# A change to a kernel

A Trainium2 kernel in raw Bass. Each change is traced through the code before it is run; then its result is given, and at the end why.

## The inputs

From the reference program:

~~~python
D_MODEL = 1024
BATCH = 1
SEQ = 256
DEPTH = 4
N_MIXERS = 3
N_RET_LAYERS = (DEPTH + 2) // 3
N_CONV_LAYERS = (DEPTH + 1) // 3
N_ATTN_LAYERS = DEPTH // 3
RET_QK_DIM = 256
RET_HEADS = D_MODEL // RET_QK_DIM
RET_V_DIM = 2 * RET_QK_DIM
RET_CHUNK = 128
RET_ROPE_BASE = 10000.0
RET_QK_WIDTH = RET_HEADS * RET_QK_DIM
RET_V_WIDTH = RET_HEADS * RET_V_DIM
RET_IN_WIDTH = 2 * RET_QK_WIDTH + 2 * RET_V_WIDTH
CONV_WIDTH = 31
CONV_PAD = (CONV_WIDTH - 1) // 2
ATTN_HEAD_DIM = 64
ATTN_HEADS = D_MODEL // ATTN_HEAD_DIM
DILATION_GROUPS = ((128, 1), (512, 4), (2048, 16))
N_ATTN_GROUPS = len(DILATION_GROUPS)
ATTN_IN_WIDTH = N_ATTN_GROUPS * 3 * ATTN_HEADS * ATTN_HEAD_DIM
ROPE_THETA = 500000.0
ROT_DIM = ATTN_HEAD_DIM // 4
FFN_HIDDEN = -(-8 * D_MODEL // (3 * 256)) * 256
RMS_EPS = 1e-6
LN_EPS = 1e-5
MASK_VALUE = -1e30
DEPTH_2 = 2
N_META = 16
EPS = 1e-6
A_HEADS = 4
A_WIDTH = D_MODEL
A_HEAD_DIM = A_WIDTH // A_HEADS
A_CHUNK = 64
B_WIDTH = D_MODEL
B_BLOCKS = 8
def setup_inputs(seed=0):
    out = dict(first_inputs(seed))
    for name, value in second_inputs(seed + 1).items():
        if name != "x":
            out[name + "_2"] = value
    return out
def setup_inputs(seed=0):
    import zlib
    import numpy as np
    out = dict(_drawn_inputs(seed))
    spreads = {}
    factors = {'mlstm_norm_2': 4.501,
     'lru_conv_b_2': 8.0,
     'lru_b_r_2': 200.0,
     'lru_b_i_2': 64.0,
     'c_lambda_2': 8.0,
     'c_subln_2': 20.739,
     'norm_mlp_2': 2.836,
     'lru_w_r_2': 3.277}
    for name, (base, spread) in spreads.items():
        noise = np.random.default_rng([zlib.crc32(name.encode()), seed]).standard_normal(out[name].shape)
        drawn = base * np.exp(spread * noise) if base else spread * noise
        out[name] = __import__('jax').numpy.asarray(drawn.astype(out[name].dtype))
    for name, factor in factors.items():
        out[name] = (out[name] * factor).astype(out[name].dtype)
    return out
~~~

## The kernel

This version passes the check below. Parts that the changes do not touch are left out, as marked.

~~~python
from contextlib import ExitStack
import math
import concourse.bass as bass
from concourse import mybir
import numpy as np
F32 = mybir.dt.float32
F32R = mybir.dt.float32r
ALU = mybir.AluOpType
ACT = mybir.ActivationFunctionType
AX = mybir.AxisListType.X
P = 128
D = 1024
DC = D // P
S1 = 256
# ... lines 15 to 17 left out
RMS_EPS, LN_EPS = 1e-6, 1e-5
RET_HEADS, RET_QK, RET_V = 4, 256, 512
FFN = 2816 // P
CONV_TAPS, CONV_PAD = 31, 15
# ... lines 22 to 27 stand in the diff
C_HEADS, C_QK = 8, 64
C_IN = 3 * DC
MLP = 32
LAMBDA_INIT = 0.8 - 0.6 * math.exp(-0.3)
# ... lines 32 to 50 left out
    for layer in range(DEPTH):
# ... lines 52 to 64 left out
    for ph, after in zip(seq, seq[1:] + [None]):
        ph.out0, ph.pair0, ph.sub0, ph.after = out, pair, sub, after
# ... lines 67 to 76 left out
def constants():
# ... lines 78 to 91 left out
    first["ret_cos"], first["ret_sin"] = np.cos(ang), np.sin(ang)
    inv = (np.float32(ROPE_THETA) ** (-np.arange(0, 16, 2, dtype=np.float32) / np.float32(16))).astype(np.float32)
    ang = (np.arange(S2, dtype=np.float32)[None, :] * inv[:, None]).astype(np.float32).astype(np.float64)
    cos, sin = np.ones((P, S2)), np.zeros((P, S2))
    for base in (0, 64):
        for i in range(16):
            cos[base + i], sin[base + i] = np.cos(ang[i % 8]), np.sin(ang[i % 8])
    first["rope_cos"], first["rope_sin"] = cos, sin
    first["rms_eps"], first["ln_eps"] = np.full((P, 1), RMS_EPS), np.full((P, 1), LN_EPS)
    first["one"] = np.ones((P, 1))
    n = np.arange(S1)
    m = np.arange(2)[:, None] * P + p[None, :]
    gap = n[None, None, :] - m[:, :, None]
# ... lines 105 to 119 stand in the diff
    second["causal_T"] = np.concatenate([np.where(r > pos, BIG, 0.0) for r in row], 1)
    second["causal"] = np.concatenate([np.where(pos > r, -BIG, 0.0) for r in row], 1)
    sel = np.zeros((P, A_HEADS * P))
    for h in range(A_HEADS):
        sel[h, h * P:(h + 1) * P] = 1.0
    second["sel"] = sel
    def packed(parts):
        where, at = {}, 0
        for name, a in parts.items():
            where[name] = (at, a.shape[1])
            at += a.shape[1]
        return np.ascontiguousarray(np.concatenate(list(parts.values()), 1), dtype=np.float32), where
# ... lines 132 to 145 left out
def build(nc, dram, out, const_at):
# ... lines 147 to 149 left out
    with ExitStack() as ctx:
# ... lines 151 to 154 left out
        def sem(name):
            return ctx.enter_context(nc.semaphore(name))
# ... lines 157 to 162 left out
        xt = sb("xn", [P, 4, S2])
# ... lines 164 to 173 left out
        rstd = sb("rstd", [P, S2])
# ... lines 175 to 182 left out
        PS = ctx.enter_context(nc.psum_tensor("acc", [P, 8, 512], F32))
# ... lines 184 to 188 left out
        proj1 = chunks(arena, 0, 48, S1)
# ... lines 190 to 199 left out
        def const(name):
            for buf, at in ((ca, at_a), (cb, at_b), (cb, at_c)):
                if name in at:
                    return buf[:, at[name][0]:at[name][0] + at[name][1]]
            raise KeyError(name)
        def param(name, c=0, n=1):
            return par[:, PARAM_AT[name] + c:PARAM_AT[name] + c + n]
        ident, mean, ones, swap = const("ident"), const("mean"), const("ones"), const("swap")
        rope_cos, rope_sin = const("rope_cos"), const("rope_sin")
        rms_eps, ln_eps, one = const("rms_eps"), const("ln_eps"), const("one")
        x_loaded = sem("x_loaded")
        consts_loaded = sem("consts_loaded")
        tables_loaded = sem("tables_loaded")
        consts2_loaded = sem("consts2_loaded")
        meta_loaded = sem("meta_loaded")
        weights_loaded = [sem(f"weights{s}_loaded") for s in range(SLOTS)]
        hi_ready = sem("hi_ready")
        split_ready = sem("split_ready")
        sub_multiplied = sem("sub_multiplied")
        square_summed = sem("square_summed")
        y_added = sem("y_added")
        y_squared = sem("y_squared")
        xt_ready, xh_ready, x_split = sem("xt_ready"), sem("xh_ready"), sem("x_split")
        part_ready, part_hi, part_lo = sem("part_ready"), sem("part_hi"), sem("part_lo")
        scaled = sem("post_scaled")
        out_evacuated = sem("out_evacuated")
        gate_ready = sem("gate_ready")
        pair_done = sem("pair_done")
        squares_ready = sem("squares_ready")
        sum_ready = sem("sum_ready")
        rstd_ready = sem("rstd_ready")
        x_ready = sem("x_ready")
        act_chain = sem("act_chain")
        dve_chain = sem("dve_chain")
        final_ready = sem("final_ready")
# ... lines 235 to 241 stand in the diff
        def evacuated(phase, n=None):
            return FREE_BANKS + phase.out0 + (phase.outs if n is None else n)
        def pairs_done(phase):
            return FREE_PAIRS + phase.pair0 + phase.units // 2
        def region(buf, at, *shape):
            n = int(np.prod(shape))
            v = buf[:, at:at + n]
            if len(shape) == 2:
                v = v.rearrange("p (a b) -> p a b", a=shape[0])
            return v
        def spread(row, n):
            return row.unsqueeze(1).to_broadcast((row.shape[0], n, row.shape[1]))
        ret_v = region(arena, 48 * S1, 2, 2048)
        ret_v_heads = ret_v.rearrange("p t (h d) -> p t h d", d=RET_V)
        ret_half = region(arena, 48 * S1, 4, 1024)
        ret_decay = region(arena, 64 * S1, RET_HEADS, 512)
        ret_p = region(arena, 72 * S1, 2, 512)
        ret_exp = region(arena, 72 * S1, 4, 512)
        ret_sq = region(arena, 76 * S1, 4, S1)
        ret_o = region(arena, 80 * S1, 4, S1)
        ret_hi = [proj1_r[:, 32 + n, :] for n in range(16)]
        ret_lo = [proj1_r[:, (2 * (n // 4) + n % 2) + (8 if n % 4 >= 2 else 0), :] for n in range(16)]
        lg = small[:, 0:16]
        conv_acc, conv_sq, conv_mix = (proj1[:, n * DC:(n + 1) * DC, :] for n in range(1, 4))
        conv_u = chunks(arena, 48 * S1, DC, S1 + 2 * CONV_PAD)
        conv_diag = region(arena, 57 * S1, 2 * PE_TAPS, P)
# ... lines 268 to 282 stand in the diff
        ab_v = region(arena, AB_IN * S2, 3, A_DIM)
        ab_row = region(arena, AB_IN * S2 + 3 * A_DIM, 10, S2)
        r_in, r_f, r_e, r_l, r_lf, r_F, r_a, r_m, r_en, r_sum = (ab_row[0:A_HEADS, i, :] for i in range(10))
        ab_raw = arena[:, AB_IN * S2 + 3 * A_DIM + (10 + 2 * DC) * S2:]
        ab_t = region(ab_raw, 0, 3, S2)
        ab_w = region(ab_raw, 3 * S2, 3, S2)
        ab_p = region(ab_raw, 6 * S2, 3, S2)
        ab_den = region(ab_raw, 9 * S2, 2, S2)
        ab_hh = region(ab_raw, 11 * S2, 2, S2)
        ab_sq = region(ab_raw, 13 * S2, 2, S2)
        ab_r = region(ab_raw, 15 * S2, 1, S2)[:, 0, :]
# ... lines 294 to 316 left out
        def sems(prefix, names):
            return {n: sem(prefix + n) for n in names.split()}
        ret_sem = sems("ret_", "lg_ready exponent_ready decay_ready half_rotated roped scores_ready p_ready "
                               "o_ready squares_ready sum_ready rstd_ready gated split")
        conv_sem = sems("conv_", "diag_ready taps_summed tapped folded acc_ready mean_ready centered squares_ready var_ready rstd_ready scaled mixed split")
        att_sem = sems("att_", "rotated roped v_staged v_turned v_ready scores_ready max_ready p_ready den_ready "
                               "p_turned pt_ready o_ready o_scaled o_turned mixed")
        ab_sem = sems("ab_", "gate_sums log_in log_ready rows_ready floor_in floor_ready turned cols_ready v_turned "
# ... lines 325 to 328 left out
        gates_split = sem("gate_weights_split")
        att_rounded, c_scaled, c_rounded = sem("att_rounded"), sem("c_output_scaled"), sem("c_output_rounded")
        c_sem = sems("c_", "lam_in lam_exp rotated roped v_staged v_turned v_ready scores_ready max_ready p_ready "
# ... lines 332 to 370 left out
        def _(pe):
# ... lines 372 to 414 left out
            def retention(j, layer):
# ... lines 416 to 419 left out
                def scores(hd):
                    acc = PS[:, 4 + hd % 2, :]
                    for kt in range(2):
                        for c in range(2):
                            last = nc.tensor.matmul(acc[:, kt * S1:(kt + 1) * S1],
                                                    proj1[:, 8 + 2 * hd + c, kt * P:(kt + 1) * P], proj1[:, 2 * hd + c, :],
                                                    start=(c == 0), stop=(c == 1))
                    last.then_inc(R["scores_ready"], 1)
                scores(0)
                for hd in range(RET_HEADS):
                    n = 4 * j + hd
                    pe.wait_ge(R["p_ready"], n + 1)
# ... lines 432 to 468 left out
            def conv(src, ready):
                C = conv_sem
# ... lines 471 to 501 left out
            def attention(src, ready):
# ... lines 503 to 505 left out
                def rotate(i, g):
                    pe.wait_ge(out_evacuated, i * NU + evacuated(phase, 2 * g + 2))
                    for w in range(2):
                        last = nc.tensor.matmul(PS[:, 2 + g, w * S1:(w + 1) * S1], swap, proj1[:, 2 * g + w, :], start=True, stop=True)
                    last.then_inc(A["rotated"], 1)
                def turn_v(i):
                    pe.wait_ge(out_evacuated, i * NU + evacuated(phase, 0))
                    pe.wait_ge(A["mixed"], i)
                    for g in range(3):
                        for kt in range(2):
# ... lines 516 to 546 stand in the diff
                    for it in range(2):
                        last = nc.tensor.transpose(PS[:, 7, S1 + it * P:S1 + (it + 1) * P], att_o[:, it, :], ident)
                    last.then_inc(A["o_turned"], 1)
                def turn(i, project, attend, ready=None):
                    for n in range(NU):
# ... lines 552 to 554 left out
                        if attend:
                            if n == 0:
                                turn_v(i)
                                scores(i, 0)
                            if n == 1:
                                scores(i, 1)
                            if 2 <= n <= 5:
# ... lines 562 to 574 stand in the diff
                    turn(i, True, True)
                turn(DC, False, True)
            def gates():
                pe.wait_ge(gates_split, 1)
                for k in range(DC):
                    pe.wait_ge(x_split, DC * (2 * DEPTH) + k + 1)
                    for gate in range(2):
                        cols = slice(gate * A_HEADS, (gate + 1) * A_HEADS)
# ... lines 583 to 585 left out
            def mlstm(src, ready):
# ... lines 587 to 589 left out
                def scores(hd):
                    pe.wait_ge(out_evacuated, evacuated(phase, hd * phase.body + 4))
                    if hd:
                        pe.wait_ge(A["h_ready"], hd)
                    else:
                        pe.wait_ge(A["floor_ready"], 1)
                    nc.tensor.matmul(PS[:, 2, 0:S2], sel[0:A_HEADS, hd * P:(hd + 1) * P], r_m, start=True, stop=True)\
                        .then_inc(A["run_ready"], 1)
                    for st, (t0, tl) in enumerate(TILES2):
                        for c in range(2):
                            last = nc.tensor.matmul(PS[0:tl, 3 + st, 0:S2], proj2[:, 8 + 2 * hd + c, t0:t0 + tl],
                                                    proj2[:, 2 * hd + c, :], start=(c == 0), stop=(c == 1))
                        last.then_inc(A["scores_ready"], 1)
# ... lines 603 to 610 left out
                def mix(hd):
                    pe.wait_ge(A["p_ready"], 3 * hd + 3)
# ... lines 613 to 627 left out
                for i in range(A_HEADS + 1):
                    for n in range(phase.body):
# ... lines 630 to 641 left out
                        elif n == 5:
# ... lines 643 to 646 left out
                            last.then_inc(A["turned"], 1)
# ... lines 648 to 659 left out
            def diff_attention(src, ready):
# ... lines 661 to 668 left out
                def scores(i, u, normed_before):
                    t0, tl = TILES2[u]
                    if u == 0:
                        pe.wait_ge(A["roped"], i)
                    if u == 2:
                        if normed_before:
                            pe.wait_ge(c_logged, i - 2)
                        pe.wait_ge(A["roped"], i)
                        pe.sem_inc(wait_taken, 1)
                    for e in range(2):
                        rows = slice(64 * e, 64 * e + 64)
                        acc = (PS[:, 2 + e, 0:P], PS[:, 2 + e, P:P + S1], PS[0:META, 4 + e, 0:S2])[u]
                        last = nc.tensor.matmul(acc, c_q[rows, t0:t0 + tl], c_k[rows, 0:t0 + tl], start=True, stop=True)
                    last.then_inc(A["scores_ready"], 1)
                def turn_p(i, u):
# ... lines 684 to 687 left out
                    for st in range(u + 1):
                        s0, sl = TILES2[st]
                        at = c_at[st] + t0
# ... lines 691 to 771 left out
                                  lambda k: (att_sem["mixed"], k + 2))
# ... lines 773 to 789 left out
                                  lambda k: (ab_sem["mixed"], k // 2 + 1) if k < DC else (lru_sem["done"], 1))
# ... lines 791 to 793 left out
                                  lambda k: (c_sem["mixed"], k + 1))
# ... lines 795 to 801 left out
        def _(act):
# ... lines 803 to 850 left out
                    act.wait_ge(ret_sem["roped"], 8 * j + 8)
# ... lines 852 to 880 left out
            def rms(n):
                step(nc.scalar.activation(lnv[:, 0:n], PS[:, 4, 0:n], ACT.Ln, bias=rms_eps))
                nc.scalar.activation(rstd[:, 0:n], lnv[:, 0:n], ACT.Exp, scale=-0.5).then_inc(rstd_ready, 1)
# ... lines 884 to 897 left out
            def round_normed(number, n):
                for c in range(DC):
                    act.wait_ge(xt_ready, DC * number + c + 1)
                    nc.scalar.activation(xn_hi[n][:, c, :], xt[:, c % 4, 0:n], ACT.Copy).then_inc(xh_ready, 1)
# ... lines 902 to 907 left out
            def decay():
                for hd in range(RET_HEADS):
                    act.wait_ge(ret_sem["exponent_ready"], 4 + hd + 1)
                    nc.scalar.activation(ret_decay[:, hd, :], ret_exp[:, hd, :], ACT.Exp).then_inc(ret_sem["decay_ready"], 1)
            def retention(j):
                R = ret_sem
                for hd in range(RET_HEADS):
# ... lines 915 to 923 left out
                    nc.scalar.activation(rstd[:, 0:S1], lnv[:, 0:S1], ACT.Exp, scale=-0.5).then_inc(R["rstd_ready"], 1)
            def conv_in(phase):
                C = conv_sem
                def unit(i, u):
                    q = u // 2
                    if u % 2 == 0:
                        wait_unit(phase, i, u)
                        nc.scalar.activation(silu[:, q, 0:S1], PS[:, u, 0:S1], ACT.Sigmoid,
                                             bias=param("conv_b_in", DC, DC)[:, bass.ds(i * 2 + q, 1)]).then_inc(gate_ready, 1)
# ... lines 933 to 939 left out
            def conv():
                C = conv_sem
# ... lines 942 to 944 left out
                step(nc.scalar.activation(lnv[:, 0:S1], PS[:, 7, 0:S1], ACT.Ln, bias=ln_eps))
                nc.scalar.activation(rstd[:, 0:S1], lnv[:, 0:S1], ACT.Exp, scale=-0.5).then_inc(C["rstd_ready"], 1)
                act.wait_ge(C["scaled"], 1)
                for c in range(DC):
                    nc.scalar.activation(conv_mix[:, c, :], conv_sq[:, c, :], ACT.Silu, bias=param("conv_ln_b", c),
                                         scale=param("conv_ln_g", c)).then_inc(C["mixed"], 1)
            def attention():
                A = att_sem
                phase = ph["att_in"]
# ... lines 954 to 966 stand in the diff
                                         scale=att_rden[:, u % 2:u % 2 + 1]).then_inc(A["o_scaled"], 1)
                def turn(i, project, attend, after=None):
                    for n in range(NU):
                        if project:
                            following = (phase, i, n + 1) if n + 1 < NU or after is None else (after, 0, 0)
                            split(*following)
# ... lines 973 to 980 stand in the diff
                            act.wait_ge(sub_multiplied, i * (NU * phase.sps) + multiplied(phase, n + 1))
                            if attend:
                                if n < 6:
                                    act.wait_ge(A["roped"], i * 3 + (n // 2 - 2))
                                else:
                                    act.wait_ge(A["v_turned"], i)
                            nc.scalar.activation(proj1[:, n, :], PS[:, n % 2, 0:S1], ACT.Copy).then_inc(out_evacuated, 1)
# ... lines 988 to 992 left out
            def mlstm_rows():
# ... lines 994 to 996 left out
                nc.scalar.activation(r_l, r_l, ACT.Ln, bias=one[0:A_HEADS, :]).then_inc(A["log_ready"], 1)
                act.wait_ge(A["floor_in"], 1)
                nc.scalar.activation(r_en, r_sum, ACT.Exp, scale=-1.0).then_inc(A["floor_ready"], 1)
            def mlstm():
                A = ab_sem
                phase = ph["ab_qkvo"]
                def weights(hd):
                    for st, (_, tl) in enumerate(TILES2):
                        act.wait_ge(A["shifted"], 3 * hd + st + 1)
                        nc.scalar.activation(ab_w[0:tl, st, :], ab_t[0:tl, st, :], ACT.Exp, bias=ab_col[0:tl, st, hd:hd + 1],
                                             scale=-1.0).then_inc(A["w_ready"], 1)
# ... lines 1008 to 1020 left out
                def factor(hd):
# ... lines 1022 to 1024 left out
                    nc.scalar.activation(ab_r, lnv[:, :], ACT.Exp, scale=-0.5).then_inc(A["rstd_ready"], 1)
                for i in range(A_HEADS + 1):
                    for n in range(phase.body):
# ... lines 1028 to 1045 left out
                        if i < A_HEADS:
# ... lines 1047 to 1050 left out
                            nc.scalar.activation(proj2[:, 8 * (n // 2) + 2 * i + n % 2, :], PS[:, n % 2, 0:S2],
                                                 ACT.Copy if n < 6 else ACT.Sigmoid).then_inc(out_evacuated, 1)
# ... lines 1053 to 1059 left out
            def lru_unit(i, u):
                L = lru_sem
                if u == 1:
                    act.wait_ge(L["loga_ready"], i + 1)
                    nc.scalar.activation(lru_a[:, i, :], lru_r[:, i, :], ACT.Exp)
                    nc.scalar.activation(lru_r[:, i, :], lru_r[:, i, :], ACT.Tanh, scale=-1.0).then_inc(L["a_ready"], 1)
                if u == 2:
                    act.wait_ge(L["gelu_in"], i + 1)
                    nc.scalar.activation(sq[:, 1, :], sq[:, 0, :], ACT.Tanh, scale=math.sqrt(2.0 / math.pi)).then_inc(L["gelu_ready"], 1)
# ... lines 1069 to 1078 left out
            def diff_attention():
# ... lines 1080 to 1090 left out
                def copy_p(i):
                    act.wait_ge(A["p_turned"], i * 3 - 3)
                    for st, (s0, sl) in enumerate(TILES2):
                        at = c_at[st]
                        last = nc.scalar.activation(c_pt[0:sl, st, s0:S2], PS[0:sl, 6, at + s0:at + S2], ACT.Copy)
                    last.then_inc(A["pt_ready"], 1)
# ... lines 1097 to 1143 left out
            for layer in range(DEPTH):
                if layer == 0:
                    step(nc.scalar.activation(lg, param("decay", 0, 16), ACT.Exp))
                    nc.scalar.activation(lg, lg, ACT.Ln, bias=one, scale=-1.0).then_inc(ret_sem["lg_ready"], 1)
# ... lines 1148 to 1181 left out
            for layer in range(2):
# ... lines 1183 to 1192 left out
                else:
                    act.wait_ge(c_sem["lam_in"], 1)
                    nc.scalar.activation(lam_s[:, 2:4], lam_s[:, 0:2], ACT.Exp).then_inc(c_sem["lam_exp"], 1)
# ... lines 1196 to 1203 left out
        def _(dve):
# ... lines 1205 to 1209 left out
            stt = nc.vector.scalar_tensor_tensor
            def split_part(phase, i, u, j):
# ... lines 1212 to 1215 left out
                nc.vector.tensor_tensor(w_lo[sub % phase.subs][:, 0:n, :], raw[slot][:, j * SUB:j * SUB + n, :],
                                        w_hi[sub % phase.subs][:, 0:n, :].bitcast(F32), ALU.subtract).then_inc(split_ready, 1)
# ... lines 1218 to 1220 left out
            def stream(phase, unit=None):
# ... lines 1222 to 1227 left out
                for u in range(phase.body):
                    if u + 1 < phase.body:
                        split(phase, turns - 1, u + 1)
                    elif phase.after:
                        split(phase.after, 0, 0)
                    if unit:
# ... lines 1234 to 1240 stand in the diff
                    nc.vector.tensor_tensor(xn_lo[n][:, c, :], xt[:, c % 4, 0:n], xn_hi[n][:, c, :].bitcast(F32), ALU.subtract)\
                        .then_inc(x_split, 1)
# ... lines 1243 to 1250 stand in the diff
                rest(DC - 1)
            def sum_squares(k, phase, n, unit=None):
                per = phase.body // phase.upo
                step(nc.vector.memset(ssum[:, 0:n], 0.0))
                def output(i, u):
# ... lines 1256 to 1262 left out
                    nc.vector.tensor_tensor(ssum[:, 0:n], ssum[:, 0:n], sq[:, o, 0:n], ALU.add).then_inc(y_added, 1)
                stream(phase, output)
            def post_norm(k, col):
                first = DC * post_index(k)
                dve.wait_ge(rstd_ready, k + 1)
                def update(c):
                    dve.wait_ge(scaled, first + c + 1)
                    nc.vector.tensor_tensor(x[:, c, :], x[:, c, :], y[:, c, 0:S1], ALU.add).then_inc(x_ready, 1)
# ... lines 1271 to 1285 left out
            def split_hidden(hi, lo, t, i, number, first):
                nc.vector.tensor_copy(hi, t).then_inc(part_hi, 1)
                dve.wait_ge(part_hi, i + (first + number + 1))
                nc.vector.tensor_tensor(lo, t, hi.bitcast(F32), ALU.subtract).then_inc(part_lo, 1)
# ... lines 1290 to 1321 left out
            def rotate(j, phase):
                R = ret_sem
                cos, sin = const("ret_cos"), const("ret_sin")
# ... lines 1325 to 1328 left out
                def begin(m, parity):
# ... lines 1330 to 1333 left out
                    nc.vector.tensor_tensor(t[:, 3, :], x1, sin, ALU.mult).then_inc(R["half_rotated"], 1)
                def end(m, parity):
                    x1, x2, t = parts(m, parity)
                    nc.vector.tensor_tensor(t[:, 2, :], x2, cos, ALU.mult).then_inc(R["half_rotated"], 1)
                    dve.wait_ge(R["half_rotated"], m * 2 + (16 * j + 2))
                    nc.vector.tensor_tensor(x1, t[:, 0, :], t[:, 1, :], ALU.subtract)
                    nc.vector.tensor_tensor(x2, t[:, 2, :], t[:, 3, :], ALU.add).then_inc(R["roped"], 1)
# ... lines 1341 to 1384 left out
            def conv():
                C = conv_sem
# ... lines 1387 to 1389 left out
                def product(i, q):
# ... lines 1391 to 1393 left out
                    stt(conv_u[:, i * 2 + q, CONV_PAD:CONV_PAD + S1], PS[:, u, 0:S1],
                        param("conv_b_in", 0, DC)[:, bass.ds(i * 2 + q, 1)], silu[:, q, 0:S1], ALU.add, ALU.mult).then_inc(pair_done, 1)
# ... lines 1396 to 1407 left out
                def fold(m, parity):
                    dve.wait_ge(C["tapped"], m * len(mine) + len(mine))
                    nc.vector.tensor_tensor(conv_acc[:, m, :], conv_acc[:, m, :], conv_odd[:, parity, :], ALU.add).then_inc(C["folded"], 1)
                def combine(m, parity):
                    dve.wait_ge(C["folded"], m + 1)
                    dve.wait_ge(C["taps_summed"], m + 3)
                    stt(conv_acc[:, m, :], PS[:, 4 + parity, 0:S1], param("conv_b_dw", 0, DC)[:, bass.ds(m, 1)], conv_acc[:, m, :],
                        ALU.add, ALU.add).then_inc(C["acc_ready"], 1)
# ... lines 1416 to 1442 left out
                nc.vector.tensor_tensor(conv_acc, conv_acc, spread(PS[:, 6, 0:S1], DC), ALU.subtract).then_inc(C["centered"], 1)
                softplus()
                dve.wait_ge(C["rstd_ready"], 1)
                nc.vector.tensor_tensor(conv_sq, conv_acc, spread(rstd[:, 0:S1], DC), ALU.mult).then_inc(C["scaled"], 1)
                for c in range(DC):
                    dve.wait_ge(C["mixed"], c + 1)
                    step(nc.vector.tensor_copy(conv_hi[:, c, :], conv_mix[:, c, :]))
                    nc.vector.tensor_tensor(conv_lo[:, c, :], conv_mix[:, c, :], conv_hi[:, c, :].bitcast(F32), ALU.subtract)\
                        .then_inc(C["split"], 1)
            def attention():
# ... lines 1453 to 1501 stand in the diff
                            following = (phase, i, n + 1) if n + 1 < NU or after is None else (after, 0, 0)
                            split(*following)
                        if attend:
                            if 3 <= n <= 6:
                                copy_p(i, n - 3)
                            if 1 <= n <= 4:
                                maxima(i, n - 1)
# ... lines 1509 to 1516 left out
                dve.sem_inc(A["mixed"], 1)
# ... lines 1518 to 1527 left out
            def mlstm_rows():
# ... lines 1529 to 1533 left out
                stt(r_e, r_f, -1.0, r_f, ALU.mult, ALU.min).then_inc(A["log_in"], 1)
# ... lines 1535 to 1540 left out
                nc.vector.tensor_tensor(r_sum, r_F, r_m, ALU.add).then_inc(A["floor_in"], 1)
                dve.wait_ge(A["floor_in"], 1)
                dve.sem_inc(A["rows_ready"], 1)
            def mlstm():
# ... lines 1545 to 1547 left out
                def columns():
                    dve.wait_ge(A["turned"], 1)
# ... lines 1550 to 1559 left out
                def weights(hd):
                    for st, (_, tl) in enumerate(TILES2):
                        dve.wait_ge(A["scores_ready"], 3 * hd + st + 1)
                        dve.wait_ge(A["w_ready"], 3 * hd + st + 1)
                        stt(ab_p[0:tl, st, :], PS[0:tl, 3 + st, 0:S2], A_DIM ** -0.5, ab_w[0:tl, st, :], ALU.mult, ALU.mult)\
                            .then_inc(A["p_ready"], 1)
# ... lines 1566 to 1575 left out
                def take(hd):
# ... lines 1577 to 1582 left out
                    nc.vector.tensor_tensor(lo, ab_hh, hi.bitcast(F32), ALU.subtract).then_inc(A["mixed"], 1)
                    dve.wait_ge(A["mixed"], hd + 1)
# ... lines 1585 to 1693 left out
            def diff_attention():
# ... lines 1695 to 1698 left out
                def rope(i):
# ... lines 1700 to 1703 left out
                    nc.vector.tensor_tensor(c_k, proj2[:, i + 7, :], rope_cos, ALU.mult).then_inc(c_rot, 1)
                    dve.wait_ge(c_rot, i)
                    nc.vector.tensor_tensor(c_q, c_q, c_t[:, 0, :], ALU.add)
                    nc.vector.tensor_tensor(c_k, c_k, c_t[:, 1, :], ALU.add).then_inc(A["roped"], 1)
                def maxima(i, u):
                    t0, tl = TILES2[u]
                    m = c_max[0:tl, u, :]
                    dve.wait_ge(A["scores_ready"], i * 3 + (max(u, 1) - 2))
# ... lines 1712 to 1718 left out
                    nc.vector.tensor_scalar(m[:, 2:4], m[:, 0:2], -0.125, None, ALU.mult).then_inc(A["max_ready"], 1)
                def weights(i, u):
# ... lines 1721 to 1724 left out
                    dve.wait_ge(A["p_ready"], i * 3 + (u - 5))
# ... lines 1726 to 1729 left out
                    stt(c_pd[0:tl, u, 0:n], p0, den[:, 0:1], p1, ALU.mult, ALU.add).then_inc(A["pd_ready"], 1)
                def take_o(i):
                    dve.wait_ge(A["rstd_ready"], i - 2)
                    stt(c_o, PS[:, 7, 0:S2], subln, c_r, ALU.mult, ALU.mult).then_inc(c_scaled, 1)
# ... lines 1734 to 1737 left out
                    nc.vector.tensor_tensor(c_lo[:, i - 3, :], c_o, c_hi[:, i - 3, :].bitcast(F32), ALU.subtract).then_inc(A["mixed"], 1)
# ... lines 1739 to 1772 left out
            def final_norm():
                dve.wait_ge(rstd_ready, 21)
                for c in range(DC):
                    stt(y[:, c, :], h[:, c, :], param("norm_final", c), rstd[:, :], ALU.mult, ALU.mult).then_inc(final_ready, 1)
# ... lines 1777 to 1781 left out
            lam = param("lru_lambda", 0, DC)
            stt(lam_t[:, 0, :], lam, -1.0, lam, ALU.mult, ALU.min).then_inc(lru_sem["lam_ready"], 1)
            for layer in range(DEPTH):
                j = layer // 3
# ... lines 1786 to 1792 stand in the diff
                    stream(ph[f"ret_g{layer}"])
                    retention(j, layer)
                    sum_squares(4 * layer + 1, ph[f"ret_out{layer}"], S1)
                elif layer % 3 == 1:
# ... lines 1797 to 1802 left out
                pre_norm(4 * layer + 2, 2 * layer + 1, x, S1, "norm_w", (4 * layer + 2) * DC)
# ... lines 1804 to 1824 left out
def kernel(**inputs):
# ... lines 1826 to 1842 left out
    for layer in range(DEPTH):
# ... lines 1844 to 1855 left out
        else:
            u = units(a["attn_w_in"][0]).reshape(3, 3, DC, P, D)
            order = [(g, w) for g in range(3) for w in range(2)] + [(g, 2) for g in range(3)]
# ... lines 1859 to 1873 left out
    for layer in range(2):
# ... lines 1875 to 1902 left out
~~~

## The check

Each version is built for the chip and then run in the instruction-level simulator with its race detector on. The run must end, and the outputs must be finite and agree with the reference within bounds. A version can fail by a data race, a semaphore race, a deadlock, NaN or inf, wrong values, a read of memory that it has not written, or a refusal by the build. The simulator fills memory that was never written with NaN and refuses most reads of bytes that still belong to an earlier tile.

## Change 1, to the kernel above

~~~diff
--- before.py
+++ after.py
@@ -22,6 +22,7 @@
 PE_TAPS = 13
 GROUPS = ((128, 1), (512, 4), (2048, 16))
 ATT_IN = 3 * 3 * DC
+RESIDUES = 4
 A_HEADS, A_DIM = 4, 256
 AB_IN = 6 * DC
 LRU_TAPS, LRU_C = 4, 8.0
@@ -105,15 +106,16 @@
     first_b = {}
     first_b["after"] = np.concatenate([np.maximum(gap[t], 0) for t in range(2)], 1)
     first_b["before"] = np.concatenate([np.maximum(-gap[t], 0) for t in range(2)], 1)
+    order = np.arange(S1).reshape(S1 // RESIDUES, RESIDUES).T.reshape(-1)
     masks = []
     for it in range(2):
-        q = it * P + p[:, None]
-        k = np.arange(S1)[None, :]
-        for window, dil in GROUPS[:1] if it else GROUPS:
+        q = order[it * P + p][:, None]
+        for g, (window, dil) in enumerate(GROUPS):
+            k = (order if g == 0 else order[it * P:(it + 1) * P])[None, :]
             radius = window // (2 * dil)
             live = ((q - k) % dil == 0) & (np.abs(q // dil - k // dil) <= radius)
             masks.append(np.where(live, 0.0, -BIG))
-            assert dil == 1 or (live == ((q - k) % dil == 0)).all()
+            assert dil % RESIDUES == 0 or dil == 1
     first_b["att_mask"] = np.concatenate(masks, 1)
     pos = np.arange(S2)[None, :]
     row = [t0 + p[:, None] for t0, _ in TILES2]
@@ -235,7 +237,7 @@
         out_stored = sem("out_stored")
         wait_taken = sem("wait_taken")
         c_logged, c_rot, c_m1, c_d1, c_d2 = (sem("c_" + n) for n in ("logged", "rotation_parts", "maxima", "den_inverse", "scaled"))
-        att_rot, att_m1, att_m2 = (sem("att_" + n) for n in ("rotation_parts", "maxima", "maximum"))
+        att_rot, att_m1 = (sem("att_" + n) for n in ("rotation_parts", "maxima"))
         FREE_BANKS, FREE_PAIRS, FREE_SUBS = 4, 2, 4
         def multiplied(phase, units):
             return units * phase.sps + (FREE_SUBS + phase.sub0)
@@ -268,15 +270,19 @@
         conv_odd = region(arena, 70 * S1, 2, S1)
         conv_hi, conv_lo = proj1_r[:, 4 * DC:5 * DC, :], proj1_r[:, 5 * DC:6 * DC, :]
         att_raw = arena[:, 9 * S1:]
-        att_q = region(att_raw, 0, 3, S1)
-        att_k = region(att_raw, 768, 3, S1)
+        att_qk = region(att_raw, 0, 6, S1)
+        att_q, att_k = (att_qk.rearrange("p (g w) t -> p g w t", w=2)[:, :, w, :] for w in range(2))
         att_vn = region(att_raw, 2304, 6, P)
-        att_s = region(att_raw, 3072, 2, 768)
-        att_p = region(att_raw, 4608, 2, 768)
-        att_pt = region(att_raw, 6144, 2, 768)
+        att_s = region(att_raw, 3072, 2, 512)
+        att_p = region(att_raw, 4608, 2, 512)
+        att_pt = region(att_raw, 6144, 2, 512)
         att_o = region(att_raw, 7680, 2, P)
         att_t = region(att_raw, 7936, 6, S1)
         att_hi, att_lo = chunks(arena_r, 9 * S1 + 9728, DC, S1), chunks(arena_r, 9 * S1 + 9728 + DC * S1, DC, S1)
+        def by_residue(row):
+            return row.rearrange("p (j r) -> p r j", r=RESIDUES)
+        def in_residues(row):
+            return row.rearrange("p (r j) -> p r j", r=RESIDUES)
         att_max = small[:, 16:26].rearrange("p (u k) -> p u k", u=2)
         att_den = small[:, 26:28]
         att_rden = small[:, 28:30]
@@ -516,31 +522,33 @@
                             last = nc.tensor.transpose(PS[:, 6 + g // 2, (g % 2) * S1 + kt * P:(g % 2) * S1 + (kt + 1) * P],
                                                        proj1[:, 6 + g, kt * P:(kt + 1) * P], ident)
                     last.then_inc(A["v_turned"], 1)
-                def scores(i, u):
-                    e, it = u // 2, u % 2
-                    rows = slice(64 * e, 64 * e + 64)
-                    if u == 0:
+                def scores(i, it):
+                    if it == 0:
                         pe.wait_ge(A["roped"], i * 3)
-                    for g in range(3):
-                        last = nc.tensor.matmul(PS[:, 2 + 2 * (u % 2) + g // 2, (g % 2) * S1:(g % 2 + 1) * S1],
-                                                att_q[rows, g, it * P:(it + 1) * P], att_k[rows, g, :], start=True, stop=True)
+                    tile = slice(it * P, (it + 1) * P)
+                    for g, (keys, at) in enumerate(((slice(0, S1), 0), (tile, S1), (tile, S1 + P))):
+                        for e in range(2):
+                            rows = slice(64 * e, 64 * e + 64)
+                            last = nc.tensor.matmul(PS[:, 2 + 2 * it + e, at:at + keys.stop - keys.start],
+                                                    att_q[rows, g, tile], att_k[rows, g, keys], start=True, stop=True)
                     last.then_inc(A["scores_ready"], 1)
                 def turn_p(i, u):
                     if u == 0:
                         pe.wait_ge(A["v_ready"], i)
                     else:
-                        pe.wait_ge(A["pt_ready"], i * 8 + (2 * u - 8))
+                        pe.wait_ge(A["pt_ready"], i * 4 + (u - 4))
                     pe.wait_ge(A["p_ready"], i * 4 + (u - 3))
-                    for t in range(6):
-                        last = nc.tensor.transpose(PS[:, 6 + t // 4, (t % 4) * P:(t % 4 + 1) * P],
-                                                   att_p[:, u % 2, t * P:(t + 1) * P], ident)
+                    for t in range(4):
+                        last = nc.tensor.transpose(PS[:, 6, t * P:(t + 1) * P], att_p[:, u % 2, t * P:(t + 1) * P], ident)
                     last.then_inc(A["p_turned"], 1)
                 def mix(i, u):
-                    if u == 3:
-                        pe.wait_ge(A["pt_ready"], i * 8)
-                    for t in range(6):
+                    e, it = u % 2, u // 2
+                    if u:
+                        pe.wait_ge(A["o_scaled"], i * 4 + (u - 4))
+                    pe.wait_ge(A["pt_ready"], i * 4 + (u - 3))
+                    for t, v in enumerate((0, 1, 2 + it, 4 + it)):
                         last = nc.tensor.matmul(PS[:, 7, S1 + u * 64:S1 + (u + 1) * 64], att_pt[:, u % 2, t * P:(t + 1) * P],
-                                                att_vn[:, t, (u // 2) * 64:(u // 2 + 1) * 64], start=(t == 0), stop=(t == 5))
+                                                att_vn[:, v, e * 64:(e + 1) * 64], start=(t == 0), stop=(t == 3))
                     last.then_inc(A["o_ready"], 1)
                 def turn_o(i):
                     pe.wait_ge(A["o_scaled"], i * 4)
@@ -562,13 +570,11 @@
                                 turn_p(i, n - 2)
                             if 3 <= n <= 6:
                                 mix(i, n - 3)
-                            if 2 <= n <= 3:
-                                scores(i, n)
                             if n == 7:
                                 turn_o(i)
                         if project and 4 <= n <= 6:
                             if attend:
-                                pe.wait_ge(A["p_ready"], i * 4 + (-1 if n < 6 else 0))
+                                pe.wait_ge(A["max_ready"], i * 4 + (n - 7))
                             rotate(i, n - 4)
                 turn(0, True, False, ready)
                 with pe.Fori(1, DC) as i:
@@ -954,13 +960,10 @@
                 NU = phase.body
                 def exp(i, u):
                     act.wait_ge(A["max_ready"], i * 4 + (u - 3))
-                    nc.scalar.activation(att_p[:, u % 2, :], att_s[:, u % 2, :], ACT.Exp, bias=att_max[:, u % 2, 4:5],
+                    nc.scalar.activation(att_p[:, u % 2, :], att_s[:, u % 2, :], ACT.Exp, bias=att_max[:, u % 2, 1:2],
                                          scale=0.125, accum_out=att_den[:, u % 2:u % 2 + 1]).then_inc(A["p_ready"], 1)
-                def copy_p(i, u):
-                    act.wait_ge(A["p_turned"], i * 4 + (u - 3))
-                    nc.scalar.activation(att_pt[:, u % 2, 512:768], PS[:, 7, 0:S1], ACT.Copy).then_inc(A["pt_ready"], 1)
                 def scale_o(i, u):
-                    e, it = u // 2, u % 2
+                    e, it = u % 2, u // 2
                     act.wait_ge(A["o_ready"], i * 4 + (u - 3))
                     act.wait_ge(A["den_ready"], i * 4 + (u - 3))
                     nc.scalar.activation(att_o[:, it, e * 64:(e + 1) * 64], PS[:, 7, S1 + u * 64:S1 + (u + 1) * 64], ACT.Copy,
@@ -973,8 +976,6 @@
                         if attend:
                             if 4 <= n <= 7:
                                 scale_o(i, n - 4)
-                            if 3 <= n <= 6:
-                                copy_p(i, n - 3)
                             if 1 <= n <= 4:
                                 exp(i, n - 1)
                         if project:
@@ -1234,7 +1235,7 @@
                         unit(turns - 1, u)
             def wait_unit(phase, i, u):
                 dve.wait_ge(sub_multiplied, i * (phase.body * phase.sps) + multiplied(phase, u + 1))
-            def pre_norm(k, number, src, n, weight, col):
+            def pre_norm(k, number, src, n, weight, col, residues=False):
                 dve.wait_ge(rstd_ready, k + 1)
                 def rest(c):
                     dve.wait_ge(xh_ready, DC * number + c + 1)
@@ -1243,8 +1244,10 @@
                 for c in range(DC):
                     if c >= 4:
                         dve.wait_ge(x_split, DC * number + c - 3)
-                    stt(xt[:, c % 4, 0:n], src[:, c, 0:n], param(weight, col + c), rstd[:, 0:n], ALU.mult, ALU.mult)\
-                        .then_inc(xt_ready, 1)
+                    out, value, scale = xt[:, c % 4, 0:n], src[:, c, 0:n], rstd[:, 0:n]
+                    if residues:
+                        out, value, scale = in_residues(out), by_residue(value), by_residue(scale)
+                    stt(out, value, param(weight, col + c), scale, ALU.mult, ALU.mult).then_inc(xt_ready, 1)
                     if c >= 2:
                         rest(c - 2)
                 rest(DC - 2)
@@ -1453,49 +1456,48 @@
                 A = att_sem
                 phase = ph["att_in"]
                 NU = phase.body
-                mask = const("att_mask").rearrange("p (n k) -> p n k", k=S1)
-                mask_of = ((0, 1, 2), (3, 1, 2))
-                cos, sin = rope_cos[:, 0:S1], rope_sin[:, 0:S1]
+                mask = const("att_mask").rearrange("p (n k) -> p n k", k=512)
+                cos, sin = (by_residue(row[:, 0:S1]).unsqueeze(1).to_broadcast((P, 2, RESIDUES, S1 // RESIDUES))
+                            for row in (rope_cos, rope_sin))
+                def pair(v):
+                    return v.rearrange("p w (r j) -> p w r j", r=RESIDUES)
                 def rope(i, g):
+                    turned = PS[:, 2 + g, :].rearrange("p (w r j) -> p w r j", w=2, r=RESIDUES)
                     dve.wait_ge(A["rotated"], i * 3 + (g + 1))
-                    nc.vector.tensor_tensor(att_t[:, 2 * g, :], PS[:, 2 + g, 0:S1], sin, ALU.mult)
-                    nc.vector.tensor_tensor(att_t[:, 2 * g + 1, :], PS[:, 2 + g, S1:512], sin, ALU.mult)
-                    nc.vector.tensor_tensor(att_q[:, g, :], proj1[:, 2 * g, :], cos, ALU.mult)
-                    nc.vector.tensor_tensor(att_k[:, g, :], proj1[:, 2 * g + 1, :], cos, ALU.mult).then_inc(att_rot, 1)
+                    nc.vector.tensor_tensor(pair(att_t[:, 2 * g:2 * g + 2, :]), turned, sin, ALU.mult)
+                    nc.vector.tensor_tensor(pair(att_qk[:, 2 * g:2 * g + 2, :]), pair(proj1[:, 2 * g:2 * g + 2, :]), cos, ALU.mult)\
+                        .then_inc(att_rot, 1)
                     dve.wait_ge(att_rot, i * 3 + (g + 1))
-                    nc.vector.tensor_tensor(att_q[:, g, :], att_q[:, g, :], att_t[:, 2 * g, :], ALU.add)
-                    nc.vector.tensor_tensor(att_k[:, g, :], att_k[:, g, :], att_t[:, 2 * g + 1, :], ALU.add).then_inc(A["roped"], 1)
+                    nc.vector.tensor_tensor(att_qk[:, 2 * g:2 * g + 2, :], att_qk[:, 2 * g:2 * g + 2, :], att_t[:, 2 * g:2 * g + 2, :],
+                                            ALU.add).then_inc(A["roped"], 1)
                 def copy_v(i):
                     dve.wait_ge(A["v_turned"], i)
                     nc.vector.tensor_copy(att_vn[:, 0:4, :].rearrange("p a b -> p (a b)"), PS[:, 6, :])
                     nc.vector.tensor_copy(att_vn[:, 4:6, :].rearrange("p a b -> p (a b)"), PS[:, 7, 0:S1]).then_inc(A["v_ready"], 1)
                 def maxima(i, u):
-                    it, m = u % 2, att_max[:, u % 2, :]
-                    dve.wait_ge(A["scores_ready"], i * 4 + (u - 3))
+                    it, m = u // 2, att_max[:, u % 2, :]
+                    dve.wait_ge(A["scores_ready"], i * 2 + (it - 1))
+                    if u >= 2:
+                        dve.wait_ge(A["p_ready"], i * 4 + (u - 5))
                     dve.sem_inc(wait_taken, 1)
-                    for g in range(3):
-                        last = nc.vector.tensor_tensor_reduce(
-                            att_s[:, u % 2, g * S1:(g + 1) * S1], PS[:, 2 + 2 * (u % 2) + g // 2, (g % 2) * S1:(g % 2 + 1) * S1],
-                            mask[:, mask_of[it][g], :], 1.0, -3e38, ALU.add, ALU.max, m[:, g:g + 1])
-                    last.then_inc(att_m1, 1)
+                    nc.vector.tensor_tensor_reduce(att_s[:, u % 2, :], PS[:, 2 + u, :], mask[:, it, :], 1.0, -3e38, ALU.add, ALU.max,
+                                                   m[:, 0:1]).then_inc(att_m1, 1)
                     dve.wait_ge(att_m1, i * 4 + (u - 3))
-                    nc.vector.tensor_reduce(m[:, 3:4], m[:, 0:3], AX, ALU.max).then_inc(att_m2, 1)
-                    dve.wait_ge(att_m2, i * 4 + (u - 3))
-                    nc.vector.tensor_scalar(m[:, 4:5], m[:, 3:4], -0.125, None, ALU.mult).then_inc(A["max_ready"], 1)
+                    nc.vector.tensor_scalar(m[:, 1:2], m[:, 0:1], -0.125, None, ALU.mult).then_inc(A["max_ready"], 1)
                 def copy_p(i, u):
                     if u >= 2:
                         dve.wait_ge(A["o_scaled"], i * 4 + (u - 5))
                     dve.wait_ge(A["p_ready"], i * 4 + (u - 3))
                     nc.vector.reciprocal(att_rden[:, u % 2:u % 2 + 1], att_den[:, u % 2:u % 2 + 1]).then_inc(A["den_ready"], 1)
                     dve.wait_ge(A["p_turned"], i * 4 + (u - 3))
-                    nc.vector.tensor_copy(att_pt[:, u % 2, 0:512], PS[:, 6, :]).then_inc(A["pt_ready"], 1)
+                    nc.vector.tensor_copy(att_pt[:, u % 2, :], PS[:, 6, :]).then_inc(A["pt_ready"], 1)
                 def take_o(i):
                     dve.wait_ge(A["o_turned"], i)
                     dve.sem_inc(wait_taken, 1)
-                    nc.vector.tensor_copy(att_hi[:, i - 1, :], PS[:, 7, S1:512]).then_inc(att_rounded, 1)
+                    nc.vector.tensor_copy(by_residue(att_hi[:, i - 1, :]), in_residues(PS[:, 7, S1:512])).then_inc(att_rounded, 1)
                     dve.wait_ge(att_rounded, i)
-                    nc.vector.tensor_tensor(att_lo[:, i - 1, :], PS[:, 7, S1:512], att_hi[:, i - 1, :].bitcast(F32),
-                                            ALU.subtract).then_inc(A["mixed"], 1)
+                    nc.vector.tensor_tensor(by_residue(att_lo[:, i - 1, :]), in_residues(PS[:, 7, S1:512]),
+                                            by_residue(att_hi[:, i - 1, :].bitcast(F32)), ALU.subtract).then_inc(A["mixed"], 1)
                 def turn(i, project, attend, after=None):
                     for n in range(NU):
                         if project:
@@ -1786,7 +1788,7 @@
                 if layer == 0:
                     exponents(0)
                     split(phases[0], 0, 0)
-                pre_norm(4 * layer, 2 * layer, x, S1, "norm_w", (4 * layer) * DC)
+                pre_norm(4 * layer, 2 * layer, x, S1, "norm_w", (4 * layer) * DC, layer % 3 == 2)
                 if layer % 3 == 0:
                     rotate(j, ph[f"ret_qk{layer}"])
                     stream(ph[f"ret_v{layer}"])
~~~

### Trace

1. Hunks in order.
   - `RESIDUES = 4` is added.
   - `att_mask`: host tables are rebuilt in residue order, two blocks of 512 columns.
   - Semaphore `att_m2` is dropped.
   - Arena views: `att_qk` interleaves q and k; `att_s`, `att_p`, `att_pt` shrink to 512 columns per slot; two reorder helpers appear.
   - PE: `scores(i, it)` writes banks 2 to 5; `turn_p` uses bank 6 only; `mix` uses four tiles, bank 7; the `rotate` guard moves from `p_ready` to `max_ready`.
   - ACT: the exp bias moves to column 1, its `copy_p` is removed, and `scale_o` renumbers e and it.
   - DVE: `pre_norm` gets an optional permutation; `rope`, `maxima`, `copy_p`, `take_o` are rewritten.
   - The layer call passes `layer % 3 == 2`.

2. Permutation. `order` is `arange(256).reshape(64, 4).T.reshape(-1)`, so `order[64r+j] = 4j+r`. In `pre_norm`, `in_residues(out)` addresses 64r+j and `by_residue(value)` addresses 4j+r, with the scale permuted alike. `xn_hi` and `xn_lo` derive from `xt` linearly. Projections therefore come out in residue order, and the rotary tables read through `by_residue` match. `take_o` writes `by_residue(att_hi)` from `in_residues(PS)`, so natural order returns before the output projection. Of DEPTH 4, only layer 2 satisfies `layer % 3 == 2`, the attention layer.

3. Do 128 keys suffice for dilations 4 and 16? Query tile 0 holds residues 0 and 1 modulo 4, tile 1 holds 2 and 3. A key with `(q-k) % 4 == 0` has the same residue and lies in the same tile; dilation 16 is stricter. Group 0 keeps 256 keys. Mask width is 2*(256+128+128) = 1024, equal to the former 4*256. Score columns 0, 256 and 384 match the mask blocks.

4. Value tiles. `turn_v` gives tile 2g+kt. `mix` picks `(0, 1, 2 + it, 4 + it)`, that is group 0 whole, then tile it of groups 1 and 2, matching the four transposed 128-column pieces. With u = 2*it+e, `maxima` reads `PS[:, 2 + u, :]`, and `scores` wrote bank 2+2*it+e: the same bank. `scale_o` uses e = u%2, it = u//2, agreeing with `mix`, and all four quarters of `att_o` are filled.

5. Can the two 64-row tiles collide in a bank? They are row tiles, and the Trainium skill's PSUM page says different row tiles must not write one bank at once. Here e=0 writes bank 2 or 4 and e=1 bank 3 or 5, so neighbouring matmuls never share one. The three pieces in a bank each use start and stop alone, so cleared bits harm nothing.

6. Bank reuse by `rotate`. At turn i, n=4, the wait is `i*4-3 = (i-1)*4+1`, so maxima 0 has read bank 2, which `rotate(i, 0)` writes. At n=5 the wait is i*4-2, bank 3; at n=6 it is i*4-1, bank 4. For i=1 the values are 1, 2, 3; for i=7 they are 25, 26, 27. Turn 8 does not project. Bank 5 is next written by `scores(i+1, 1)` after `roped >= 3(i+1)`; `rope(i, 2)` needs `rotate(i, 2)` at n=6, while maxima 3 is issued at n=4. The placement of `rope` is in left-out lines, though it is not altered.

7. `att_qk` overwrite: `rope(i, g)` waits for `rotated`, issued on PE after both scores of turn i, and that skill states matmuls complete in program order. The score reads are finished.

8. Slot reuse over u. `maxima(2)` writes `att_s` and `att_max` slot 0 after `p_ready >= (i-1)*4+1`, so exp 0 has read them. `maxima(3)` waits for exp 1. The first two of the next turn follow `copy_p(i, 3)` on DVE, which waited `p_ready = 4i`. Exp u overwrites `att_p` and `att_den`: on DVE at n=3, `copy_p(0)` precedes `maxima(2)`, so `max_ready` for 2 implies the p_turned wait for 0 was met and the reciprocal issued earlier on the same queue.

9. The scratch probabilities: `copy_p(2)` waits `o_scaled >= (i-1)*4+1`, so mix 0 and its scaling are done. For u=0 of a new turn, `p_turned` follows the previous mix 3 on PE. `pt_ready` now has one incrementer, four per turn: `turn_p(u)` needs (i-1)*4+u and `mix(u)` needs (i-1)*4+u+1. Both counts fit.

10. Bank 7. Did dropping ACT's `copy_p` leave a hole? `turn_p` no longer writes bank 7. `mix(u)` for u>0 waits `o_scaled >= (i-1)*4+u`, so ACT has finished reading piece u-1. Mix 0 follows `turn_p(0)`, which waited `v_ready`, so DVE's copy out of bank 7 is over. `turn_o` waits 4i. `turn_v` waits `mixed >= i`, unchanged with one increment per `take_o` plus the initial `sem_inc`. No bank 7 pair overlaps.

11. Deadlock with the new waits? Trip 1: PE n=1 scores 1; n=2 turn_p 0 needs exp 0 (ACT n=1) and copied values. PE n=3 turns 1, then mix 0 needs copy_p 0 (DVE n=3), which needs turn_p 0. PE n=4 mix 1 needs scale_o 0 (ACT n=4), which needs mix 0. ACT's n=3 evacuation needs PE's n=3 projection, issued earlier. Mix 3 at n=6 needs scale_o 2 (ACT n=6), which needs mix 2 at n=5. `maxima(2)` at n=3 needs exp 0. At the last turn, i=8, the same chain has no projection. All dependencies point backwards.

12. Score counts: two per turn. `maxima` waits `i*2+it-1`: i=1 gives 1,1,2,2; i=8 gives 15,15,16,16. Correct, and only PE increments.

13. Operand forms. `rope` uses partition plus free dims 2, 4, 64 with steps 0, 1, 4. The DVE page calls the tensor_tensor layout three 3-D patterns, and the SBUF page keeps the partition count separate, so three free dims fit. Each DVE operation has one PSUM input. `turned` is 512 columns in one bank. Writes to `att_hi` keep 4-byte elements and stay inside one partition. The same-engine product and sum are separated by `att_rot`; the first product is issued before the one that increments.

14. Initialisation: `att_qk` spans 1536, below `att_vn` at 2304; every slot is written wholly before reading: 512 scores, 512 exps, 512 transposed columns. `att_max` column 1 is written by `tensor_scalar` before exp waits `max_ready`.

15. Nothing followed leads to a failure. The riskiest new access is `rotate` overwriting banks 2 to 4 under `max_ready`; `pe.wait_ge(A["max_ready"], i * 4 + (n - 7))` closes it bank by bank. A small doubt stays with the builder accepting the reordered dynamic views. A pass is the forecast.

Verdict before the run: it passes the check (chance of passing: 87 in 100).

### Result

The version passed the check. It also gave the right result on a Trainium2 chip.

## Why change 1 passed

A near version failed with a data race:

~~~text
PsumBankConflict: PSUM bank conflict (core 0): PE WRITE(acc) and the earlier Activation READ(acc) both use PSUM bank 7, partitions 0-31, and nothing orders them: the earlier instruction is Activation instruction #883 and engine PE is only synchronized with Activation instructions through #882.
Prior Instruction I-10933 : ACT Activation wait:S[att_den_ready]>=R[Activation_tmp_10879] out=[dt.float32@arena_49_set+9984:[[25376, 128], [1, 64]]] in=[dt.float32@acc_set+3840:[[4096, 128], [1, 64]], 0, dt.float32@small_set+28:[[64, 128], [1, 1]], 0] func=ActivationFunctionType.Copy  update:S[att_o_scaled]++1
[cut]
~~~

From that version to this one:

~~~diff
--- before.py
+++ after.py
@@ -544,4 +544,6 @@
                 def mix(i, u):
                     e, it = u % 2, u // 2
+                    if u:
+                        pe.wait_ge(A["o_scaled"], i * 4 + (u - 4))
                     pe.wait_ge(A["pt_ready"], i * 4 + (u - 3))
                     for t, v in enumerate((0, 1, 2 + it, 4 + it)):
~~~

The easiest place to break is PSUM bank 7. `mix(i, u)` writes columns `S1 + u * 64`, and ScalarE's `scale_o(i, u - 1)` reads the neighbouring 64 columns. The Trainium skill's PSUM page decides the case: a TensorE write and a ScalarE read in one bank and quadrant collide even at disjoint columns.

The old order came through ScalarE's `copy_p`. `turn_p` waited for its `pt_ready` increment, and `mix(3)` waited for `i * 8`. ScalarE issued `scale_o(i, n - 4)` before `copy_p(i, n - 3)`, so `mix(u)` was ordered behind `scale_o(u - 1)`. This change removes that `copy_p`. VectorE's `copy_p` waits only for `scale_o(u - 2)`.

The new `pe.wait_ge(A["o_scaled"], i * 4 + (u - 4))` restores the order. At i=1 it waits for 1, 2, 3 at u=1, 2, 3; at i=8, for 29, 30, 31.

The near version lacks only this wait. Its message names a read at `acc_set+3840`, which is 7*512 + 256: bank 7, column S1, so `scale_o` at u=0. It writes `arena_49_set+9984`, the start of `att_o`. The PE write is not named; it is likely `mix(1)`. PE was synchronized only through #882, and the read is #883.

The trace in hindsight. The forecast was right. Step 10 decided it: `mix(u)` for u>0 waits `o_scaled >= (i-1)*4+u`, so ScalarE has read piece u-1. It did not say that the removed `copy_p` had carried this order.

Step 13 is false in "Each DVE operation has one PSUM input": the `att_qk` product with `cos` and the following add read no PSUM; the printed operations have at most one.

Step 15 ranked another access as riskiest, while the near run points to bank 7. Steps 6 and 11 leaned partly on left-out lines: the placement of `rope`, and the projection being issued earlier.

The pass settles the builder's acceptance of the reordered views. The chip result is reported separately as right.

To carry over. When a change removes an engine's copy out of a shared PSUM bank, list the other reads on that engine which its semaphore increment also ordered, and check that each next TensorE write to the bank still waits for them, even at disjoint columns.
